# A change to a kernel

A Trainium2 kernel in raw Bass. Each change is traced through the code before it is run; then its result is given, and at the end why.

## The inputs

From the reference program:

~~~python
D_MODEL = 1024
BATCH = 1
SEQ = 512
DEPTH = 1
RET_HEADS = 4
RET_DK = 128
RET_DV = 128
RET_WIDTH = RET_HEADS * RET_DV
RET_CHUNK = 128
ROPE_BASE = 10000.0
DIFF_HEADS = 4
DIFF_DK = 64
DIFF_DV = 128
DIFF_WIDTH = DIFF_HEADS * DIFF_DV
Q_BLOCK = 128
MIX_WIDTH = RET_WIDTH + DIFF_WIDTH
COL_SIZES = (RET_HEADS * RET_DK, RET_HEADS * RET_DK, RET_WIDTH, RET_WIDTH,
             DIFF_HEADS * 2 * DIFF_DK, DIFF_HEADS * 2 * DIFF_DK, DIFF_WIDTH)
IN_COLS = sum(COL_SIZES)
COL_SPLITS = tuple(int(s) for s in np.cumsum(COL_SIZES)[:-1])
PEER_HEADS = 8
PEER_N_KEYS = 128
PEER_N_EXPERTS = PEER_N_KEYS * PEER_N_KEYS
PEER_D_QUERY = 256
PEER_D_HALF = PEER_D_QUERY // 2
PEER_TOPK = 16
PEER_TOKEN_CHUNK = 128
DEEPNORM_ALPHA = (2.0 * DEPTH) ** 0.25
DEEPNORM_BETA = (8.0 * DEPTH) ** -0.25
LN_EPS = 1e-5
kernel_name = "hymba_retnet_diffattn_peer_deepnorm"
_drawn_inputs = setup_inputs
def setup_inputs(seed: int = 0) -> dict:
    key = jax.random.key(seed)
    ks = jax.random.split(key, 24)
    nrm = lambda k, shape, s: jax.random.normal(k, shape, jnp.float32) * s
    L = DEPTH
    beta = DEEPNORM_BETA
    col_scale = jnp.concatenate([
        jnp.full((COL_SIZES[0] + COL_SIZES[1],), 1.0),
        jnp.full((COL_SIZES[2],), beta),
        jnp.full((COL_SIZES[3] + COL_SIZES[4] + COL_SIZES[5],), 1.0),
        jnp.full((COL_SIZES[6],), beta),
    ]).astype(jnp.float32)
    w_in = nrm(ks[1], (L, D_MODEL, IN_COLS), D_MODEL ** -0.5) * col_scale
    return {
        "x": nrm(ks[0], (BATCH, SEQ, D_MODEL), 1.0),
        "w_in": w_in,
        "ret_gn_g": 1.0 + nrm(ks[2], (L, RET_WIDTH), 0.02),
        "ret_gn_b": nrm(ks[3], (L, RET_WIDTH), 0.02),
        "diff_lambda_q1": nrm(ks[4], (L, DIFF_DK), 0.1),
        "diff_lambda_k1": nrm(ks[5], (L, DIFF_DK), 0.1),
        "diff_lambda_q2": nrm(ks[6], (L, DIFF_DK), 0.1),
        "diff_lambda_k2": nrm(ks[7], (L, DIFF_DK), 0.1),
        "diff_subln_g": 1.0 + nrm(ks[8], (L, DIFF_WIDTH), 0.02),
        "w_out": nrm(ks[9], (L, MIX_WIDTH, D_MODEL), MIX_WIDTH ** -0.5 * beta),
        "ln1_g": 1.0 + nrm(ks[10], (L, D_MODEL), 0.02),
        "ln1_b": nrm(ks[11], (L, D_MODEL), 0.02),
        "peer_w_query": nrm(ks[12], (L, D_MODEL, PEER_HEADS * PEER_D_QUERY), D_MODEL ** -0.5),
        "peer_sub_keys": nrm(ks[13], (L, PEER_HEADS, 2, PEER_N_KEYS, PEER_D_HALF), PEER_D_HALF ** -0.5),
        "peer_u": nrm(ks[14], (L, PEER_N_EXPERTS, D_MODEL), D_MODEL ** -0.5),
        "peer_v": nrm(ks[15], (L, PEER_N_EXPERTS, D_MODEL), beta),
        "ln2_g": 1.0 + nrm(ks[16], (L, D_MODEL), 0.02),
        "ln2_b": nrm(ks[17], (L, D_MODEL), 0.02),
    }
def setup_inputs(seed=0):
    import zlib
    import numpy as np
    out = dict(_drawn_inputs(seed))
    spreads = {}
    factors = {'ret_gn_g': 3.17, 'ret_gn_b': 3.066, 'diff_subln_g': 2.763, 'ln2_g': 2.856, 'ln2_b': 2.874}
    for name, (base, spread) in spreads.items():
        noise = np.random.default_rng([zlib.crc32(name.encode()), seed]).standard_normal(out[name].shape)
        drawn = base * np.exp(spread * noise) if base else spread * noise
        out[name] = __import__('jax').numpy.asarray(drawn.astype(out[name].dtype))
    for name, factor in factors.items():
        out[name] = (out[name] * factor).astype(out[name].dtype)
    return out
~~~

## The kernel

This version passes the check below. Parts that the changes do not touch are left out, as marked.

~~~python
import concourse.bass as bass
from concourse import mybir
from contextlib import ExitStack
fp32 = mybir.dt.float32
i32 = mybir.dt.int32
u32 = mybir.dt.uint32
ALU = mybir.AluOpType
ACT = mybir.ActivationFunctionType
AX = mybir.AxisListType
P = 128
S = 512
D = 1024
KD = D // P
NB = S // P
H = 4
HW = 512
DK = 64
HC = 16
PH = 8
TOPK = 16
E = PH * TOPK
ALPHA = 2.0 ** 0.25
LAMBDA_INIT = 0.8 - 0.6
EPS = 1e-5
LOWEST = -3.0e38
MASKED = -1.0e30
WAVES = [[0], [1, 2, 3]]
# ... lines 28 to 33 stand in the diff
def proj_fills():
    out = []
    for w, blocks in enumerate(WAVES):
        for g in range(WIN):
            if g in (DQ, DKK):
                out += [(w, g, h, "act") for h in (range(H) if w else [None])]
            else:
                out += [(w, g, b, "dve" if g in (RQ, RK, RG) else "act") for b in blocks]
    return out
FILLS = proj_fills()
def takes(n, who):
    return sum(f[3] == who for f in FILLS[:n])
def rots(n):
    return sum(f[1] in (RQ, RK) for f in FILLS[:n])
def gates(n):
# ... lines 49 to 54 stand in the diff
    with ctx:
        def sb(name, shape, dt=fp32):
            return ctx.enter_context(nc.sbuf_tensor(name, shape, dt))
        def sem(name):
            return ctx.enter_context(nc.semaphore(name))
        wt = sb("wt", [P, NW, KD, HW])
        actT = sb("actT", [P, KD, S])
        xs = sb("xs", [P, NB, D])
        qT = sb("qT", [P, H, 3 * P])
        kT = sb("kT", [P, H, S])
        rv = sb("rv", [P, NB, HW])
        swish = sb("swish", [P, 3, HW])
        dqT = sb("dqT", [P, H, 3 * P])
        dkT = sb("dkT", [P, H, S])
        dv = sb("dv", [P, NB, HW])
        keys = sb("keys", [P, HC, P])
        dec = sb("dec", [P, 2, HW])
        rp = sb("rp", [P, 2, NB, 64])
        lng = sb("lng", [P, 2, D])
        gn = sb("gn", [P, 3, HW])
        ident = sb("ident", [P, P])
        mask = sb("mask", [P, P])
        ring = sb("ring", [P, RING, D])
        attn = sb("attn", [P, 3 * HW])
        probs = attn[:, 0:2 * HW].rearrange("p (c n) -> p c n", c=2)
        aT = attn[:, 2 * HW:3 * HW]
        qq = attn[:, :].rearrange("p (i t) -> p i t", i=4)
        wide = sb("wide", [P, 4 * HW])
# ... lines 83 to 100 stand in the diff
        st = sb("st", [P, 4, 6])
        mv = sb("mv", [P, 4, 2])
        rstd = sb("rstd", [P, 4])
# ... lines 104 to 106 left out
        zsum = sb("zsum", [P, 2])
        rz = sb("rz", [P, 2])
        ssq = sb("ssq", [P, 4])
# ... lines 110 to 120 stand in the diff
        lam_landed = sem("lam_landed")
        ln1_landed = sem("ln1_landed")
        ln2_landed = sem("ln2_landed")
        keys_landed = sem("keys_landed")
        row_landed = [sem(f"row_landed{i}") for i in range(RING)]
# ... lines 126 to 137 left out
        keys_scored = sem("keys_scored")
# ... lines 139 to 142 left out
        a_taken = sem("a_taken")
        squares_ready = sem("squares_ready")
        mix_taken = sem("mix_taken")
# ... lines 146 to 155 stand in the diff
        ret_normed = sem("ret_normed")
        max_ready = sem("max_ready")
        a_ready = sem("a_ready")
# ... lines 159 to 167 stand in the diff
        dve_step = sem("dve_step")
        iota_ready = sem("iota_ready")
        staged = sem("staged")
# ... lines 171 to 176 left out
        def _(sp):
            def wait_used(w, i):
                if i < WIN:
                    sp.wait_ge(proj_ready, sum(f[:2] <= (w, i) for f in FILLS))
                elif i < WIN + WOUT:
                    sp.wait_ge(mixer_ready, 2 * WAVES[w][-1] + i - WIN + 1)
                else:
                    s = i - WIN - WOUT
                    sp.wait_ge(query_ready, (4 + 4 * (s + 1)) if w else s + 1)
            def load_w(w, i):
# ... lines 187 to 189 left out
                if i < WIN:
                    src = w_in[:, i * HW:(i + 1) * HW]
                elif i < WIN + WOUT:
                    src = w_out[:, (i - WIN) * HW:(i - WIN + 1) * HW]
                else:
                    j = i - WIN - WOUT
# ... lines 196 to 202 stand in the diff
            load_w(0, 1)
            for i, v in enumerate((lq1, lk1, lq2, lk2)):
                sp.dma_start(lam_in[:, i, :], v.partition_broadcast(P)).then_inc(lam_landed, 16)
            sp.dma_start(mask[:], mask_in).then_inc(tabs_landed, 16)
            sp.dma_start(dec[:], decay).then_inc(tabs_landed, 16)
            for i, v in enumerate((ret_gn_g, ret_gn_b, subln_g)):
# ... lines 209 to 214 stand in the diff
            load_w(0, 4)
            sp.dma_start(keys[:], keysT).then_inc(keys_landed, 16)
            for i in range(5, PER_WAVE):
# ... lines 218 to 220 left out
            sp.wait_ge(x1_ready, NB)
            for i, v in enumerate((ln2_g, ln2_b)):
                sp.dma_start(lng[:, i, :], v.partition_broadcast(P)).then_inc(ln2_landed, 16)
            for b in range(NB):
                sp.wait_ge(block_done, b + 1)
                sp.dma_start(out[b * P:(b + 1) * P, :], xs[:, b, :]).then_inc(stored, 16)
            sp.wait_ge(stored, 16 * NB)
# ... lines 228 to 250 stand in the diff
            fill = [0]
            def turn(n):
                pe.wait_ge(rot_ready, n + 1)
                if n:
                    pe.wait_ge(rot_taken, n)
                for h in range(H):
                    last = nc.tensor.transpose(W[:, 3, h * P:(h + 1) * P], work[:, h * P:(h + 1) * P], ident[:])
                last.then_inc(rot_turned, 1)
            def project(w, blocks):
                toks = slice(blocks[0] * P, (blocks[-1] + 1) * P)
                n_tok = len(blocks) * P
                turned = 0
                for g in range(WIN):
# ... lines 264 to 267 left out
                    for part in parts:
# ... lines 269 to 274 left out
                        if not wide_tile:
                            for k in range(KD):
                                last = nc.tensor.matmul(bank, actT[:, k, part * P:(part + 1) * P],
                                                        wt[:, slot, k, :], start=(k == 0), stop=(k == KD - 1))
                        else:
                            for h in (range(H) if part is None else [part]):
                                at = h * P if part is None else 0
                                for k in range(KD):
                                    last = nc.tensor.matmul(bank[:, at:at + n_tok], wt[:, slot, k, h * P:(h + 1) * P],
                                                            actT[:, k, toks], start=(k == 0), stop=(k == KD - 1))
                        last.then_inc(proj_ready, 1)
# ... lines 286 to 289 left out
            def retention(w, b):
                q = b - WAVES[w][0]
                for jb in range(b + 1):
# ... lines 293 to 302 left out
                    for h in range(H):
                        last = nc.tensor.matmul(W[:, jb % 2, h * P:(h + 1) * P], kT[:, h, jb * P:(jb + 1) * P],
                                                qT[:, h, q * P:(q + 1) * P], start=True, stop=True)
                    last.then_inc(ret_scored, 1)
# ... lines 307 to 309 left out
                for h in range(H):
                    for jb in range(b + 1):
                        last = nc.tensor.matmul(W[:, 2, h * P:(h + 1) * P], sT[:, jb, h * P:(h + 1) * P],
                                                rv[:, jb, h * P:(h + 1) * P], start=(jb == 0), stop=(jb == b))
                last.then_inc(ret_mixed, 1)
            def diff(w, b):
                q = b - WAVES[w][0]
                keys_n = (b + 1) * P
                def score(h):
                    if h:
                        pe.wait_ge(exps_ready, H * b + h)
                    for c in range(2):
                        last = nc.tensor.matmul(W[:, c, 0:keys_n], dqT[c * DK:(c + 1) * DK, h, q * P:(q + 1) * P],
                                                dkT[c * DK:(c + 1) * DK, h, 0:keys_n], start=True, stop=True)
                    last.then_inc(diff_scored, 1)
                score(0)
                for h in range(H):
# ... lines 327 to 332 left out
                    for kb in range(b + 1):
                        last = nc.tensor.transpose(W[:, 3, kb * P:(kb + 1) * P], probs[:, 0, kb * P:(kb + 1) * P], ident[:])
                    last.then_inc(a_turned, 1)
# ... lines 336 to 338 left out
                    for kb in range(b + 1):
                        last = nc.tensor.matmul(W[:, 2, h * P:(h + 1) * P], aT[:, kb * P:(kb + 1) * P],
                                                dv[:, kb, h * P:(h + 1) * P], start=(kb == 0), stop=(kb == b))
                last.then_inc(diff_mixed, 1)
            def mixer_out(w, b):
                pe.wait_ge(mix_ready, b + 1)
                for half in range(2):
                    for k in range(4):
                        c = 4 * half + k
                        last = nc.tensor.transpose(W[:, half, k * P:(k + 1) * P], work[:, c * P:(c + 1) * P], ident[:])
                    last.then_inc(mix_turned, 1)
                pe.wait_ge(mix_taken, 2 * (b + 1))
                for half in range(2):
                    slot, landed = wslot(w, WIN + half)
                    pe.wait_ge(w_landed[slot], landed)
                    for k in range(KD):
                        last = nc.tensor.matmul(W[:, 2 + half, :], mixT[:, k, :], wt[:, slot, k, :],
                                                start=(k == 0), stop=(k == KD - 1))
                    last.then_inc(mixer_ready, 1)
                pe.wait_ge(x1_ready, b + 1)
                for half in range(2):
                    for k in range(4):
                        c = 4 * half + k
                        last = nc.tensor.transpose(W[:, half, k * P:(k + 1) * P], xs[:, b, c * P:(c + 1) * P], ident[:])
                    last.then_inc(x1_turned, 1)
            def query(w, blocks):
                n_tok = len(blocks) * P
                toks = slice(blocks[0] * P, (blocks[-1] + 1) * P)
                pe.wait_ge(x1_taken, 2 * (blocks[-1] + 1))
                pe.wait_ge(keys_landed, 16)
                fq = 16 if w else 4
                for s in range(WQ):
                    slot, landed = wslot(w, WIN + WOUT + s)
                    pe.wait_ge(w_landed[slot], landed)
                    for i in range(4):
# ... lines 374 to 376 left out
                        dst = W[:, 2 + n % 2, 0:n_tok] if w else W[:, 2 + n % 2, i * P:(i + 1) * P]
                        for k in range(KD):
                            last = nc.tensor.matmul(dst, wt[:, slot, k, i * P:(i + 1) * P], actT[:, k, toks],
                                                    start=(k == 0), stop=(k == KD - 1))
                        if w or i == 3:
                            last.then_inc(query_ready, 1)
# ... lines 383 to 406 stand in the diff
            def take_rotated(w):
                n = rotated[0]
                f = [f for f in FILLS if f[1] in (RQ, RK)][n]
                act.wait_ge(rot_turned, n + 1)
                b = f[2]
                q = b - WAVES[w][0]
                dst = qT[:, :, q * P:(q + 1) * P] if f[1] == RQ else kT[:, :, b * P:(b + 1) * P]
                nc.scalar.activation(dst, W[:, 3, :].rearrange("p (h t) -> p h t", h=H), ACT.Copy).then_inc(rot_taken, 1)
                rotated[0] += 1
            rotated = [0]
            def project(w, blocks):
                n_tok = len(blocks) * P
                toks = slice(blocks[0] * P, (blocks[-1] + 1) * P)
                for f in [f for f in FILLS if f[0] == w]:
# ... lines 421 to 423 left out
                    if g == RG:
# ... lines 425 to 427 left out
                        nc.scalar.activation(work[:, HW:2 * HW], bank, ACT.Tanh, scale=0.5).then_inc(tanh_ready, 1)
                    elif g not in (RQ, RK):
# ... lines 430 to 440 left out
                        nc.scalar.activation(dst, src, ACT.Copy).then_inc(proj_taken_act, 1)
# ... lines 442 to 444 left out
            def attention(w, b):
                keys_n = (b + 1) * P
                for h in range(H):
# ... lines 448 to 451 left out
                    for c in range(2):
                        last = nc.scalar.activation(probs[:, c, 0:keys_n], W[:, c, 0:keys_n], ACT.Exp,
                                                    bias=nmax[:, c:c + 1], scale=DK ** -0.5, accum_out=zsum[:, c:c + 1])
                    last.then_inc(exps_ready, 1)
                    act.wait_ge(a_turned, n + 1)
                    nc.scalar.activation(aT[:, 0:keys_n], W[:, 3, 0:keys_n], ACT.Copy).then_inc(a_taken, 1)
                act.wait_ge(diff_mixed, b + 1)
                for h in range(H):
                    last = nc.scalar.activation(probs[:, 1, h * P:(h + 1) * P], W[:, 2, h * P:(h + 1) * P], ACT.Square,
                                                accum_out=ssq[:, h:h + 1])
                last.then_inc(squares_ready, 1)
                for half in range(2):
                    act.wait_ge(mix_turned, 2 * b + half + 1)
                    nc.scalar.activation(mixT[:, 4 * half:4 * half + 4, :],
                                         W[:, half, :].rearrange("p (k t) -> p k t", k=4), ACT.Copy).then_inc(mix_taken, 1)
                for half in range(2):
                    act.wait_ge(x1_turned, 2 * b + half + 1)
                    nc.scalar.activation(actT[:, 4 * half:4 * half + 4, b * P:(b + 1) * P],
                                         W[:, half, :].rearrange("p (k t) -> p k t", k=4), ACT.Copy).then_inc(x1_taken, 1)
            def query(w, blocks):
                n_tok = len(blocks) * P
                for n in range(4, 20) if w else range(4):
                    act.wait_ge(query_ready, n + 1)
                    if w and n % 4 == 0 and n > 4:
                        act.wait_ge(keys_scored, 4 + (n // 4 - 1) * 3)
                    if not w and n:
                        act.wait_ge(keys_scored, n)
                    src = W[:, 2 + n % 2, :]
                    if w:
                        dst, src = qq[:, n % 4, 0:n_tok], src[:, 0:n_tok]
# ... lines 482 to 518 stand in the diff
            token_to_psum(1)
# ... lines 520 to 534 stand in the diff
            def link(ins):
                steps[0] += 1
                ins.then_inc(dve_step, 1)
                dve.wait_ge(dve_step, steps[0])
# ... lines 539 to 578 stand in the diff
                link(TS(y.bitcast(i32), t.bitcast(i32), -1.0, float(0x5F3759DF), ALU.mult, ALU.add))
                for step in range(3):
                    link(TT(out=t, in0=y, in1=y, op=ALU.mult))
                    link(TT(out=t, in0=t, in1=v, op=ALU.mult))
                    link(TS(t, t, -0.5, 1.5, ALU.mult, ALU.add))
                    link(TT(out=v if step == 2 else y, in0=y, in1=t, op=ALU.mult))
            def normalise(b, src, gain_bias):
                for half in range(2):
                    link(nc.vector.bn_stats(st[:, half, :], src[:, half * HW:(half + 1) * HW]))
                link(nc.vector.bn_aggr(mv[:, 0, :], st[:, 0:2, :].rearrange("p a b -> p (a b)")))
                link(TS(rstd[:, 0:1], mv[:, 0, 1:2], EPS, None, ALU.add))
                inverse_root(1)
                link(TS(xs[:, b, :], src, mv[:, 0, 0:1], rstd[:, 0:1], ALU.subtract, ALU.mult))
# ... lines 592 to 600 stand in the diff
                src = W[:, n % 3, :].rearrange("p (h n) -> p h n", h=H)
                a = work[:, 0:HW].rearrange("p (h n) -> p h n", h=H)
                t = work[:, HW:2 * HW].rearrange("p (h n) -> p h n", h=H)
                cos = rp[:, 0, b, :].unsqueeze(1).to_broadcast([P, H, 64])
                sin = rp[:, 1, b, :].unsqueeze(1).to_broadcast([P, H, 64])
# ... lines 606 to 608 left out
                link(TT(out=a[:, :, 0:64], in0=src[:, :, 0:64], in1=cos, op=ALU.mult))
                link(TT(out=a[:, :, 64:P], in0=src[:, :, 64:P], in1=cos, op=ALU.mult))
                link(TT(out=t[:, :, 0:64], in0=src[:, :, 64:P], in1=sin, op=ALU.mult))
                TT(out=t[:, :, 64:P], in0=src[:, :, 0:64], in1=sin, op=ALU.mult).then_inc(proj_taken_dve, 1)
                dve.wait_ge(proj_taken_dve, takes(n + 1, "dve"))
                link(TT(out=a[:, :, 0:64], in0=a[:, :, 0:64], in1=t[:, :, 0:64], op=ALU.subtract))
                TT(out=a[:, :, 64:P], in0=a[:, :, 64:P], in1=t[:, :, 64:P], op=ALU.add).then_inc(rot_ready, 1)
            def swish_gate(n):
                w, b = FILLS[n][0], FILLS[n][2]
                dve.wait_ge(tanh_ready, gates(n) + 1)
                STT(out=swish[:, b - WAVES[w][0], :], in0=work[:, HW:2 * HW], scalar=1.0, in1=W[:, n % 3, :],
                    op0=ALU.add, op1=ALU.mult).then_inc(proj_taken_dve, 1)
            def fills_of(w, g):
                return [n for n, f in enumerate(FILLS) if f[0] == w and f[1] == g]
            def decay_scores(b):
                for jb in range(b + 1):
                    off = b - jb
                    dve.wait_ge(ret_scored, tiles_before(b) + jb + 1)
                    if off < 2:
                        TT(out=sT[:, jb, :], in0=W[:, jb % 2, :], in1=dec[:, off, :], op=ALU.mult).then_inc(ret_decayed, 1)
                    else:
                        for h in range(H):
                            ins = STT(out=sT[:, jb, h * P:(h + 1) * P], in0=W[:, jb % 2, h * P:(h + 1) * P],
                                      scalar=decay_far[h] ** (off - 1), in1=dec[:, 1, h * P:(h + 1) * P],
                                      op0=ALU.mult, op1=ALU.mult)
                        ins.then_inc(ret_decayed, 1)
            def retention_norm(w, b):
# ... lines 636 to 642 left out
                for h in range(H):
                    ins = TS(work[:, h * P:(h + 1) * P], W[:, 2, h * P:(h + 1) * P], mv[:, h, 0:1], rstd[:, h:h + 1],
                             ALU.subtract, ALU.mult)
                    if h == H - 1:
                        ins.then_inc(ret_normed, 1)
# ... lines 648 to 651 left out
            def softmax_max(b, h):
# ... lines 653 to 657 left out
                TS(nmax[:], smax[:], -DK ** -0.5, None, ALU.mult).then_inc(max_ready, 1)
            def softmax_join(b, h):
# ... lines 660 to 664 left out
                STT(out=probs[:, 0, 0:keys_n], in0=probs[:, 0, 0:keys_n], scalar=rz[:, 0:1], in1=probs[:, 1, 0:keys_n],
                    op0=ALU.mult, op1=ALU.add).then_inc(a_ready, 1)
            def diff_norm(b):
                dve.wait_ge(squares_ready, b + 1)
                link(TS(rstd[:], ssq[:], 1.0 / P, EPS, ALU.mult, ALU.add))
                inverse_root(H)
                for h in range(H):
                    ins = STT(out=work[:, HW + h * P:HW + (h + 1) * P], in0=W[:, 2, h * P:(h + 1) * P],
                              scalar=rstd[:, h:h + 1], in1=gn[:, 2, h * P:(h + 1) * P], op0=ALU.mult, op1=ALU.mult)
                ins.then_inc(mix_ready, 1)
            def ln1(b):
                dve.wait_ge(mixer_ready, 2 * (b + 1))
# ... lines 677 to 737 stand in the diff
            nc.vector.reduce_sum(lam[:, 0:2], lam_v[:, :, 0, :], AX.X).then_inc(lam_dots_ready, 1)
            dve.wait_ge(lam_exp_ready, 1)
            link(TT(out=lam[:, 1:2], in0=lam[:, 3:4], in1=lam[:, 2:3], op=ALU.subtract))
            link(TS(lam[:, 0:1], lam[:, 1:2], -LAMBDA_INIT, None, ALU.add))
            dve.wait_ge(tabs_landed, 5 * 16)
            link(TS(gn[:, 0:2, :], gn[:, 0:2, :], 0.5, None, ALU.mult))
            link(TS(gn[:, 2, :], gn[:, 2, :], 1.0 - LAMBDA_INIT, None, ALU.mult))
# ... lines 745 to 752 left out
                softmax_join(0, h)
            diff_norm(0)
            dve.wait_ge(x_landed, 16)
# ... lines 756 to 784 stand in the diff
            g = 0
            for b in (2, 3):
                decay_scores(b)
                sums(0, g, g + 1)
                retention_norm(1, b)
                sums(0, g + 1, g + 2)
                g += 2
# ... lines 792 to 821 stand in the diff
    i = np.arange(P)
    rel = (i[None, :] - i[:, None])[:, None, :]
    near = np.where(rel >= 0, np.exp(np.maximum(rel, 0) * log_g[None, :, None]), 0.0)
    far = np.exp((rel + P) * log_g[None, :, None])
    decay = (np.stack([near, far], axis=1) * P ** -0.5).reshape(P, 2, HW)
    ang = np.arange(S)[:, None] * (10000.0 ** (-np.arange(64) / 64.0))[None, :]
# ... lines 828 to 830 left out
    return {"decay": decay.astype(f), "rope": rope.astype(f), "ident_in": np.eye(P, dtype=f),
            "mask_in": mask.astype(f)}, [float(v) for v in np.exp(P * log_g)]
INPUTS = ["x", "xT", "w_in", "ret_gn_g", "ret_gn_b", "diff_lambda_q1", "diff_lambda_k1", "diff_lambda_q2",
# ... lines 834 to 854 left out
~~~

## The check

Each version is built for the chip and then run in the instruction-level simulator with its race detector on. The run must end, and the outputs must be finite and agree with the reference within bounds. A version can fail by a data race, a semaphore race, a deadlock, NaN or inf, wrong values, a read of memory that it has not written, or a refusal by the build. The simulator fills memory that was never written with NaN and refuses most reads of bytes that still belong to an earlier tile.

## Change 1, to the kernel above

~~~diff
--- before.py
+++ after.py
@@ -28,6 +28,8 @@
 NW = 2
 RING = 8
 GROUPS = E // RING
+QUARTER = GROUPS // 4
+PE_ROWS = [[], [1, 3, 5, 7], [1, 3, 5, 7], [1, 3, 5, 7]]
 RQ, RK, RV, RG, DQ, DKK, DV = range(7)
 WIN, WOUT, WQ = 7, 2, 4
 PER_WAVE = WIN + WOUT + WQ
@@ -49,6 +51,10 @@
     return sum(f[1] == RG for f in FILLS[:n])
 def tiles_before(b):
     return b * (b + 1) // 2
+def dve_rows(b):
+    return [r for r in range(RING) if r not in PE_ROWS[b]]
+def diags_before(b):
+    return GROUPS * sum(len(PE_ROWS[i]) for i in range(b))
 def build(nc, x, xT, w_in, ret_gn_g, ret_gn_b, lq1, lk1, lq2, lk2, subln_g, w_out, ln1_g, ln1_b,
           w_query, keysT, peer_u, peer_v, ln2_g, ln2_b, decay, rope, ident_in, mask_in, decay_far, out):
     ctx = ExitStack()
@@ -83,18 +89,22 @@
         sT = wide[:, :].rearrange("p (j n) -> p j n", j=NB)
         mixT = wide[:, 0:D].rearrange("p (k t) -> p k t", k=KD)
         work = sb("work", [P, 2 * HW])
-        best_v = sb("best_v", [P, 3, HC, TOPK])
-        best_i = sb("best_i", [P, 3, HC, TOPK], u32)
+        best_v = sb("best_v", [P, 4, TOPK])
+        best_i = sb("best_i", [P, 4, TOPK], u32)
+        cand = sb("cand", [P, 2 * TOPK * TOPK])
         spare = sb("spare", [P, P])
-        top_v = sb("top_v", [P, PH, TOPK])
-        top_p = sb("top_p", [P, PH, TOPK], u32)
-        half_f = sb("half_f", [P, HC, TOPK])
-        pos_f = sb("pos_f", [P, E])
-        sel = sb("sel", [P, 2, E])
+        top_v = sb("top_v", [P, 2, TOPK])
+        top_p = sb("top_p", [P, 2 * TOPK], u32)
+        half_f = sb("half_f", [P, 4, TOPK])
+        pos_u = sb("pos_u", [P, 2 * TOPK], u32)
+        pos_f = sb("pos_f", [P, 2 * TOPK])
+        sel = sb("sel", [P, 2, 2 * TOPK])
         iota_i = sb("iota_i", [P, TOPK], i32)
         iota_f = sb("iota_f", [P, TOPK])
-        idx = sb("idx", [P, 2, E], i32)
-        gate = sb("gate", [P, 2, E])
+        idx = sb("idx", [P, NB, E], i32)
+        gate = sb("gate", [P, NB, E])
+        gexp = sb("gexp", [P, E])
+        diag = sb("diag", [P, max(map(len, PE_ROWS)), P])
         stage = sb("stage", [P, 2, RING], i32)
         hid = sb("hid", [P, E])
         wgt = sb("wgt", [P, E])
@@ -110,11 +120,14 @@
         lam_in = sb("lam_in", [P, 4, DK])
         lam = sb("lam", [P, 4])
         gsum = sb("gsum", [P, PH])
+        scores = {1: rv[:].rearrange("p b n -> p (b n)"), 2: kT[:].rearrange("p h n -> p (h n)"),
+                  3: dkT[:].rearrange("p h n -> p (h n)")}
         W = ctx.enter_context(nc.psum_tensor("W", [P, 4, HW], fp32))
         X = ctx.enter_context(nc.psum_tensor("X", [P, D], fp32))
         ACC = ctx.enter_context(nc.psum_tensor("ACC", [P, D], fp32))
         w_landed = [sem(f"w_landed{i}") for i in range(NW)]
         xT_landed = sem("xT_landed")
+        xT_rest_landed = sem("xT_rest_landed")
         x_landed = sem("x_landed")
         rope_landed = sem("rope_landed")
         tabs_landed = sem("tabs_landed")
@@ -146,10 +159,12 @@
         x1_taken = sem("x1_taken")
         query_taken = sem("query_taken")
         token_in_psum = sem("token_in_psum")
-        sum_started = sem("sum_started")
         gelu_ready = sem("gelu_ready")
         gate_exp_ready = sem("gate_exp_ready")
+        scores_stored = sem("scores_stored")
+        diag_ready = sem("diag_ready")
         lam_exp_ready = sem("lam_exp_ready")
+        diag_tick = sem("diag_slot_checked")
         proj_taken_dve = sem("proj_taken_dve")
         rot_ready = sem("rot_ready")
         ret_decayed = sem("ret_decayed")
@@ -159,9 +174,8 @@
         mix_ready = sem("mix_ready")
         x1_ready = sem("x1_ready")
         scores_taken = sem("scores_taken")
-        gate_in_ready = sem("gate_in_ready")
         experts_ready = sem("experts_ready")
-        row_used = sem("row_used")
+        slot_used = [sem(f"slot_used{i}") for i in range(RING)]
         weights_ready = sem("weights_ready")
         block_done = sem("block_done")
         lam_dots_ready = sem("lam_dots_ready")
@@ -196,7 +210,8 @@
                     src = w_query[:, j * HW:(j + 1) * HW]
                 src = src.rearrange("(k p) n -> p k n", p=P)
                 sp.dma_start(wt[:, n % NW, :, :], src).then_inc(w_landed[n % NW], 16)
-            sp.dma_start(actT[:], xT.rearrange("(k p) t -> p k t", p=P)).then_inc(xT_landed, 16)
+            xT_k = xT.rearrange("(k p) t -> p k t", p=P)
+            sp.dma_start(actT[:, :, 0:P], xT_k[:, :, 0:P]).then_inc(xT_landed, 16)
             load_w(0, 0)
             sp.dma_start(rp[:], rope.rearrange("c (b p) n -> p c b n", p=P)).then_inc(rope_landed, 16)
             sp.dma_start(ident[:], ident_in).then_inc(rope_landed, 16)
@@ -209,6 +224,7 @@
                 sp.dma_start(gn[:, i, :], v.partition_broadcast(P)).then_inc(tabs_landed, 16)
             load_w(0, 2)
             sp.dma_start(xs[:], x.rearrange("(b p) d -> p b d", p=P)).then_inc(x_landed, 16)
+            sp.dma_start(actT[:, :, P:S], xT_k[:, :, P:S]).then_inc(xT_rest_landed, 16)
             load_w(0, 3)
             for i, v in enumerate((ln1_g, ln1_b)):
                 sp.dma_start(lng[:, i, :], v.partition_broadcast(P)).then_inc(ln1_landed, 16)
@@ -228,23 +244,24 @@
         @block.gpsimd
         def _(pool):
             nc.gpsimd.iota(iota_i[:], pattern=[[1, TOPK]], base=0, channel_multiplier=0).then_inc(iota_ready, 1)
+            for r in range(RING):
+                nc.gpsimd.sem_inc(slot_used[r], 1)
             for b in range(NB):
-                pool.wait_ge(experts_ready, b + 1)
                 for ph, table in enumerate((peer_u, peer_v)):
-                    at = (2 * b + ph) * E
-                    with pool.Fori(0, GROUPS // 2) as i:
-                        for odd in range(2):
-                            pool.wait_ge(row_used, i * 2 * RING + odd * RING + at + 1)
+                    before = (2 * b + ph) * GROUPS
+                    with pool.Fori(0, 4) as quarter:
+                        pool.wait_ge(experts_ready, quarter + 4 * b + 1)
+                        for j in range(QUARTER):
                             nc.gpsimd.tensor_copy(
-                                stage[:, odd, :], idx[:, b % 2, bass.ds(i * 2 * RING + odd * RING, RING)]
+                                stage[:, j % 2, :], idx[:, b, bass.ds(quarter * QUARTER * RING + j * RING, RING)]
                             ).then_inc(staged, 1)
-                            pool.wait_ge(staged, i * 2 + odd + 1 + (2 * b + ph) * GROUPS)
+                            pool.wait_ge(staged, quarter * QUARTER + j + 1 + before)
                             for r in range(RING):
-                                pool.wait_ge(row_used, i * 2 * RING + odd * RING + r + at + 1)
+                                pool.wait_ge(slot_used[r], quarter * QUARTER + j + 1 + before)
                                 nc.gpsimd.sem_inc(staged_tick, 1)
                                 pool.indirect_dma_start(
                                     out=ring[:, r, :], out_offset=None, in_=table,
-                                    in_offset=bass.IndirectOffsetOnAxis(ap=stage[:, odd, r:r + 1], axis=0),
+                                    in_offset=bass.IndirectOffsetOnAxis(ap=stage[:, j % 2, r:r + 1], axis=0),
                                 ).then_inc(row_landed[r], 16)
         @block.tensor
         def _(pe):
@@ -383,24 +400,45 @@
                     pe.wait_ge(query_taken, (4 + 4 * (s + 1)) if w else s + 1)
                     for j in range(len(blocks)):
                         n = (4 if w else 0) + s * len(blocks) + j
-                        if n - (4 if w else 0) >= 2:
+                        if n >= 2 and not w:
                             pe.wait_ge(scores_taken, n - 1)
+                        if w and n - 4 >= 2:
+                            pe.wait_ge(scores_stored, n - 4 - 1)
                         for i in range(4):
                             last = nc.tensor.matmul(W[:, n % 2, i * P:(i + 1) * P], qq[:, i, j * P:(j + 1) * P],
                                                     keys[:, 4 * s + i, :], start=True, stop=True)
                         last.then_inc(keys_scored, 1)
+            def add_rows(b):
+                rows = PE_ROWS[b]
+                def group(i, start, stop):
+                    for m, r in enumerate(rows):
+                        pe.wait_ge(row_landed[r], i * 16 + 16 * ((2 * b + 1) * GROUPS + 1))
+                        pe.wait_ge(diag_ready, i * len(rows) + m + 1 + diags_before(b))
+                        for half in range(2):
+                            last = nc.tensor.matmul(
+                                ACC[:, half * HW:(half + 1) * HW], diag[:, m, :], ring[:, r, half * HW:(half + 1) * HW],
+                                start=start and m == 0, stop=stop and m == len(rows) - 1)
+                        last.then_inc(slot_used[r], 1)
+                if b > 1:
+                    pe.wait_ge(block_done, b)
+                group(0, True, False)
+                with pe.Fori(1, GROUPS - 1) as i:
+                    group(i, False, False)
+                group(GROUPS - 1, False, True)
             pe.wait_ge(xT_landed, 16)
             pe.wait_ge(rope_landed, 32)
             for w, blocks in enumerate(WAVES):
                 if w:
                     pe.wait_ge(scores_taken, 4)
-                    pe.wait_ge(experts_ready, 1)
+                    pe.wait_ge(xT_rest_landed, 16)
                 project(w, blocks)
                 for b in blocks:
                     retention(w, b)
                     diff(w, b)
                     mixer_out(w, b)
                 query(w, blocks)
+            for b in range(1, NB):
+                add_rows(b)
         @block.scalar
         def _(act):
             fill = [0]
@@ -482,37 +520,46 @@
                     else:
                         dst, src = qq[:, :, 0:P], src.rearrange("p (i t) -> p i t", i=4)
                     nc.scalar.activation(dst, src, ACT.Copy).then_inc(query_taken, 1)
-            def gate_exp(b):
-                act.wait_ge(gate_in_ready, b + 1)
-                nc.scalar.activation(gate[:, b % 2, :], pos_f[:], ACT.Exp).then_inc(gate_exp_ready, 1)
+                    if w and n % 4 == 3:
+                        s = n // 4 - 1
+                        for j, b in enumerate(blocks):
+                            m = 3 * s + j
+                            act.wait_ge(keys_scored, 4 + m + 1)
+                            nc.scalar.activation(scores[b][:, s * HW:(s + 1) * HW], W[:, (4 + m) % 2, :],
+                                                 ACT.Copy).then_inc(scores_stored, 1)
             def token_to_psum(b):
                 act.wait_ge(x1_ready, b + 1)
                 if b:
-                    act.wait_ge(row_used, RING + (2 * b - 1) * E)
+                    act.wait_ge(slot_used[RING - 1], (2 * b - 1) * GROUPS + 1)
                 for half in range(2):
                     last = nc.scalar.activation(X[:, half * HW:(half + 1) * HW], xs[:, b, half * HW:(half + 1) * HW],
                                                 ACT.Copy)
                 last.then_inc(token_in_psum, 1)
-            def start_sum(b):
+            def gelu(b):
+                act.wait_ge(experts_ready, 4 * b + 4)
                 if b:
-                    act.wait_ge(block_done, b)
-                for half in range(2):
-                    last = nc.scalar.activation(ACC[:, half * HW:(half + 1) * HW], xs[:, b, half * HW:(half + 1) * HW],
-                                                ACT.Copy, scale=ALPHA)
-                last.then_inc(sum_started, 1)
-            def gelu(b):
-                act.wait_ge(row_used, RING + (2 * b + 1) * E)
+                    act.wait_ge(weights_ready, b)
+                nc.scalar.activation(gexp[:], gate[:, b, :], ACT.Exp).then_inc(gate_exp_ready, 1)
+                act.wait_ge(slot_used[RING - 1], (2 * b + 1) * GROUPS + 1)
                 if b:
-                    act.wait_ge(row_used, RING + 2 * b * E)
+                    act.wait_ge(slot_used[dve_rows(b - 1)[-1]], 2 * b * GROUPS + 1)
+                    if PE_ROWS[b - 1]:
+                        act.wait_ge(diag_ready, diags_before(b))
                 nc.scalar.activation(wgt[:], hid[:], ACT.Gelu).then_inc(gelu_ready, 1)
+            def diagonals(b):
+                act.wait_ge(weights_ready, b + 1)
+                with act.Fori(0, GROUPS) as i:
+                    for m, r in enumerate(PE_ROWS[b]):
+                        act.wait_ge(slot_used[r], i + (2 * b + 1) * GROUPS + 1)
+                        nc.scalar.sem_inc(diag_tick, 1)
+                        nc.scalar.activation(diag[:, m, :], ident[:], ACT.Copy,
+                                             scale=wgt[:, bass.ds(i * RING + r, 1)]).then_inc(diag_ready, 1)
             act.wait_ge(lam_dots_ready, 1)
             nc.scalar.activation(lam[:, 2:4], lam[:, 0:2], ACT.Exp).then_inc(lam_exp_ready, 1)
             project(0, WAVES[0])
             attention(0, 0)
             token_to_psum(0)
-            start_sum(0)
             query(0, WAVES[0])
-            gate_exp(0)
             project(1, WAVES[1])
             attention(1, 1)
             gelu(0)
@@ -520,15 +567,11 @@
             attention(1, 2)
             attention(1, 3)
             query(1, WAVES[1])
-            gate_exp(1)
-            start_sum(1)
             for b in range(1, NB):
-                if b + 1 < NB:
-                    gate_exp(b + 1)
                 gelu(b)
                 if b + 1 < NB:
                     token_to_psum(b + 1)
-                    start_sum(b + 1)
+                diagonals(b)
         @block.vector
         def _(dve):
             steps = [0]
@@ -539,40 +582,44 @@
             TT = nc.vector.tensor_tensor
             TS = nc.vector.tensor_scalar
             STT = nc.vector.scalar_tensor_tensor
+            def per_group(lo, hi, rows, one):
+                if hi - lo == 1:
+                    for r in rows:
+                        one(lo, r)
+                else:
+                    with dve.Fori(lo, hi) as i:
+                        for r in rows:
+                            one(i, r)
             def dots(b, lo, hi):
                 def one(i, r):
                     dve.wait_ge(row_landed[r], i * 16 + 16 * (2 * b * GROUPS + 1))
                     STT(out=ring[:, r, :], in0=ring[:, r, :], scalar=1.0, in1=X[:], op0=ALU.mult, op1=ALU.mult,
-                        accum_out=hid[:, bass.ds(i * RING + r, 1)]).then_inc(row_used, 1)
+                        accum_out=hid[:, bass.ds(i * RING + r, 1)]).then_inc(slot_used[r], 1)
                 if lo == 0:
                     dve.wait_ge(token_in_psum, b + 1)
-                    if b:
-                        dve.wait_ge(weights_ready, b)
-                if hi - lo == 1:
-                    for r in range(RING):
-                        one(lo, r)
-                else:
-                    with dve.Fori(lo, hi) as i:
-                        for r in range(RING):
-                            one(i, r)
+                per_group(lo, hi, range(RING), one)
             def sums(b, lo, hi):
+                rows = dve_rows(b)
                 def one(i, r):
+                    m = rows.index(r)
                     dve.wait_ge(row_landed[r], i * 16 + 16 * ((2 * b + 1) * GROUPS + 1))
-                    dve.wait_ge(row_used, i * RING + r + RING + (2 * b + 1) * E)
-                    STT(out=ACC[:], in0=ring[:, r, :], scalar=wgt[:, bass.ds(i * RING + r, 1)], in1=ACC[:],
-                        op0=ALU.mult, op1=ALU.add).then_inc(row_used, 1)
-                if hi - lo == 1:
-                    for r in range(RING):
-                        one(lo, r)
-                else:
-                    with dve.Fori(lo, hi) as i:
-                        for r in range(RING):
-                            one(i, r)
+                    if m:
+                        dve.wait_ge(slot_used[rows[m - 1]], i + (2 * b + 1) * GROUPS + 2)
+                    else:
+                        dve.wait_ge(slot_used[rows[-1]], i + (2 * b + 1) * GROUPS + 1)
+                    STT(out=xs[:, b, :], in0=ring[:, r, :], scalar=wgt[:, bass.ds(i * RING + r, 1)], in1=xs[:, b, :],
+                        op0=ALU.mult, op1=ALU.add).then_inc(slot_used[r], 1)
+                per_group(lo, hi, rows, one)
             def weights(b):
+                dve.wait_ge(gate_exp_ready, b + 1)
+                g = gexp[:].rearrange("p (h k) -> p h k", h=PH)
+                link(nc.vector.reduce_sum(gsum[:], g, AX.X))
+                link(nc.vector.reciprocal(gsum[:], gsum[:]))
+                link(TT(out=g, in0=g, in1=gsum[:].unsqueeze(2).to_broadcast([P, PH, TOPK]), op=ALU.mult))
+                link(TS(xs[:, b, :], xs[:, b, :], ALPHA, None, ALU.mult))
                 dve.wait_ge(gelu_ready, b + 1)
-                TT(out=wgt[:], in0=wgt[:], in1=gate[:, b % 2, :], op=ALU.mult).then_inc(weights_ready, 1)
+                TT(out=wgt[:], in0=wgt[:], in1=gexp[:], op=ALU.mult).then_inc(weights_ready, 1)
                 dve.wait_ge(weights_ready, b + 1)
-                dve.wait_ge(sum_started, b + 1)
             def inverse_root(n):
                 v, y, t = rstd[:, 0:n], root[:, 0, 0:n], root[:, 1, 0:n]
                 link(TS(t.bitcast(i32), v.bitcast(i32), 1, None, ALU.arith_shift_right))
@@ -592,9 +639,12 @@
                 link(TT(out=xs[:, b, :], in0=xs[:, b, :], in1=gain_bias[:, 0, :], op=ALU.mult))
                 return TT(out=xs[:, b, :], in0=xs[:, b, :], in1=gain_bias[:, 1, :], op=ALU.add)
             def finish(b):
-                dve.wait_ge(row_used, RING + (2 * b + 2) * E)
+                dve.wait_ge(slot_used[dve_rows(b)[-1]], (2 * b + 2) * GROUPS + 1)
+                if PE_ROWS[b]:
+                    dve.wait_ge(slot_used[PE_ROWS[b][-1]], (2 * b + 2) * GROUPS + 1)
+                    link(TT(out=xs[:, b, :], in0=xs[:, b, :], in1=ACC[:], op=ALU.add))
                 dve.wait_ge(ln2_landed, 32)
-                normalise(b, ACC[:], lng).then_inc(block_done, 1)
+                normalise(b, xs[:, b, :], lng).then_inc(block_done, 1)
             proj = [f for f in enumerate(FILLS)]
             def rotary(n):
                 b = FILLS[n][2]
@@ -677,61 +727,53 @@
                 link(STT(out=xs[:, b, :], in0=xs[:, b, :], scalar=ALPHA, in1=W[:, 2:4, :].rearrange("p a n -> p (a n)"),
                          op0=ALU.mult, op1=ALU.add))
                 normalise(b, xs[:, b, :], lng).then_inc(x1_ready, 1)
-            def best_keys(w, s, j):
-                n = (4 if w else 0) + s * len(WAVES[w]) + j
-                dve.wait_ge(keys_scored, n + 1)
+            def retrieve(b, s):
+                if b == 0:
+                    dve.wait_ge(keys_scored, s + 1)
+                    tile = W[:, s % 2, :]
+                else:
+                    dve.wait_ge(scores_stored, 3 * s + b)
+                    tile = scores[b][:, s * HW:(s + 1) * HW]
                 for i in range(4):
-                    sc = W[:, n % 2, i * P:(i + 1) * P]
-                    v, ix = best_v[:, j, 4 * s + i, :], best_i[:, j, 4 * s + i, :]
+                    sc = tile[:, i * P:(i + 1) * P]
+                    v, ix = best_v[:, i, :], best_i[:, i, :]
                     link(nc.vector.max(v[:, 0:8], sc))
                     link(nc.vector.max_index(ix[:, 0:8], v[:, 0:8], sc))
-                    ins = nc.vector.match_replace(spare[:], v[:, 0:8], sc, LOWEST)
-                    link(ins)
-                    if i == 3:
-                        nc.vector.sem_inc(scores_taken, 1)
+                    link(nc.vector.match_replace(spare[:], v[:, 0:8], sc, LOWEST))
                     link(nc.vector.max(v[:, 8:16], spare[:]))
                     link(nc.vector.max_index(ix[:, 8:16], v[:, 8:16], spare[:]))
-            def best_experts(w, b):
-                j = b - WAVES[w][0]
-                v = best_v[:, j, :, :].rearrange("p (h c) k -> p h c k", c=2)
-                cand = wide[:].rearrange("p (h a b) -> p h a b", h=PH, a=TOPK)
-                link(TT(out=cand, in0=v[:, :, 0, :].unsqueeze(3).to_broadcast([P, PH, TOPK, TOPK]),
-                        in1=v[:, :, 1, :].unsqueeze(2).to_broadcast([P, PH, TOPK, TOPK]), op=ALU.add))
-                for h in range(PH):
-                    c = wide[:, h * 256:(h + 1) * 256]
+                if b == 0:
+                    nc.vector.sem_inc(scores_taken, 1)
+                v = best_v[:].rearrange("p (h c) k -> p h c k", c=2)
+                link(TT(out=cand[:].rearrange("p (h a b) -> p h a b", h=2, a=TOPK),
+                        in0=v[:, :, 0, :].unsqueeze(3).to_broadcast([P, 2, TOPK, TOPK]),
+                        in1=v[:, :, 1, :].unsqueeze(2).to_broadcast([P, 2, TOPK, TOPK]), op=ALU.add))
+                for h in range(2):
+                    c, tp = cand[:, h * 256:(h + 1) * 256], top_p[:, h * TOPK:(h + 1) * TOPK]
                     link(nc.vector.max(top_v[:, h, 0:8], c))
-                    link(nc.vector.max_index(top_p[:, h, 0:8], top_v[:, h, 0:8], c))
+                    link(nc.vector.max_index(tp[:, 0:8], top_v[:, h, 0:8], c))
                     link(nc.vector.match_replace(c, top_v[:, h, 0:8], c, LOWEST))
                     link(nc.vector.max(top_v[:, h, 8:16], c))
-                    link(nc.vector.max_index(top_p[:, h, 8:16], top_v[:, h, 8:16], c))
-                link(nc.vector.tensor_copy(half_f[:], best_i[:, j, :, :]))
+                    link(nc.vector.max_index(tp[:, 8:16], top_v[:, h, 8:16], c))
+                link(nc.vector.tensor_copy(half_f[:], best_i[:]))
                 i_f = half_f[:].rearrange("p (h c) k -> p h c k", c=2)
-                onehot = wide[:].rearrange("p (e a) -> p e a", a=TOPK)
-                pick = wide[:].rearrange("p (h k a) -> p h k a", h=PH, k=TOPK)
-                top_pf = top_p[:].rearrange("p h k -> p (h k)")
-                if b == 0:
-                    dve.wait_ge(iota_ready, 1)
-                    link(nc.vector.tensor_copy(iota_f[:], iota_i[:]))
+                onehot = cand[:].rearrange("p (e a) -> p e a", a=TOPK)
+                pick = cand[:].rearrange("p (h k a) -> p h k a", h=2, k=TOPK)
+                n = 2 * TOPK
                 for c, (op, arg) in enumerate(((ALU.logical_shift_right, 4), (ALU.bitwise_and, 15))):
-                    link(TS(spare[:].bitcast(u32), top_pf, arg, None, op))
-                    link(nc.vector.tensor_copy(pos_f[:], spare[:].bitcast(u32)))
-                    link(TT(out=onehot, in0=pos_f[:].unsqueeze(2).to_broadcast([P, E, TOPK]),
-                            in1=iota_f[:].unsqueeze(1).to_broadcast([P, E, TOPK]), op=ALU.is_equal))
-                    link(TT(out=pick, in0=pick, in1=i_f[:, :, c, :].unsqueeze(2).to_broadcast([P, PH, TOPK, TOPK]),
+                    link(TS(pos_u[:], top_p[:], arg, None, op))
+                    link(nc.vector.tensor_copy(pos_f[:], pos_u[:]))
+                    link(TT(out=onehot, in0=pos_f[:].unsqueeze(2).to_broadcast([P, n, TOPK]),
+                            in1=iota_f[:].unsqueeze(1).to_broadcast([P, n, TOPK]), op=ALU.is_equal))
+                    link(TT(out=pick, in0=pick, in1=i_f[:, :, c, :].unsqueeze(2).to_broadcast([P, 2, TOPK, TOPK]),
                             op=ALU.mult))
                     link(nc.vector.reduce_sum(sel[:, c, :], onehot, AX.X))
-                if b >= 2:
-                    dve.wait_ge(staged, (2 * (b - 2) + 2) * GROUPS)
-                STT(out=idx[:, b % 2, :], in0=sel[:, 0, :], scalar=float(P), in1=sel[:, 1, :],
+                link(TT(out=gate[:, b, s * n:(s + 1) * n].rearrange("p (h k) -> p h k", h=2), in0=top_v[:],
+                        in1=top_v[:, :, 0:1].to_broadcast([P, 2, TOPK]), op=ALU.subtract))
+                STT(out=idx[:, b, s * n:(s + 1) * n], in0=sel[:, 0, :], scalar=float(P), in1=sel[:, 1, :],
                     op0=ALU.mult, op1=ALU.add).then_inc(experts_ready, 1)
-                TT(out=pos_f[:].rearrange("p (h k) -> p h k", h=PH), in0=top_v[:],
-                   in1=top_v[:, :, 0:1].to_broadcast([P, PH, TOPK]), op=ALU.subtract).then_inc(gate_in_ready, 1)
-                dve.wait_ge(gate_exp_ready, b + 1)
-                g = gate[:, b % 2, :].rearrange("p (h k) -> p h k", h=PH)
-                link(nc.vector.reduce_sum(gsum[:], g, AX.X))
-                link(nc.vector.reciprocal(gsum[:], gsum[:]))
-                link(TT(out=g, in0=g, in1=gsum[:].unsqueeze(2).to_broadcast([P, PH, TOPK]), op=ALU.mult))
-            nc.vector.sem_inc(row_used, RING)
+            dve.wait_ge(iota_ready, 1)
+            link(nc.vector.tensor_copy(iota_f[:], iota_i[:]))
             dve.wait_ge(lam_landed, 64)
             lam_v = lam_in[:].rearrange("p (a b) n -> p a b n", b=2)
             link(TT(out=lam_v[:, :, 0, :], in0=lam_v[:, :, 0, :], in1=lam_v[:, :, 1, :], op=ALU.mult))
@@ -756,29 +798,28 @@
             dve.wait_ge(ln1_landed, 32)
             ln1(0)
             for s in range(WQ):
-                best_keys(0, s, 0)
-            best_experts(0, 0)
-            g = 0
+                retrieve(0, s)
+                if s:
+                    dots(0, s - 1, s)
+            g = 3
             for n in fills_of(1, RQ) + fills_of(1, RK):
                 rotary(n)
                 dots(0, g, g + 1)
                 g += 1
             for n in fills_of(1, RG):
                 swish_gate(n)
-                dots(0, g, g + 1)
-                g += 1
+            dots(0, g, g + 1)
             decay_scores(1)
-            dots(0, g, g + 1)
+            dots(0, g + 1, g + 2)
             retention_norm(1, 1)
-            dots(0, g + 1, g + 2)
-            g += 2
+            dots(0, g + 2, g + 3)
+            g += 3
             for h in range(H):
                 softmax_max(1, h)
                 softmax_join(1, h)
-                if h < 3:
-                    dots(0, g, g + 1)
-                    g += 1
-            dots(0, g, GROUPS)
+                dots(0, g, g + 1)
+                g += 1
+            assert g == GROUPS
             diff_norm(1)
             ln1(1)
             weights(0)
@@ -792,30 +833,33 @@
                 for h in range(H):
                     softmax_max(b, h)
                     softmax_join(b, h)
-                    if h % 2:
-                        sums(0, g, g + 1)
-                        g += 1
+                    sums(0, g, g + 1)
+                    g += 1
                 diff_norm(b)
                 sums(0, g, g + 1)
+                g += 1
                 ln1(b)
-                g += 1
-            for s in range(WQ):
-                for j in range(3):
-                    best_keys(1, s, j)
-                    if (s * 3 + j) % 2 and g < GROUPS:
-                        sums(0, g, g + 1)
-                        g += 1
-            assert g == GROUPS
-            best_experts(1, 1)
+            sums(0, g, GROUPS)
+            retrieve(1, 0)
+            dots(1, 0, 1)
             finish(0)
+            dots(1, 1, 2)
+            for s in range(1, 4):
+                retrieve(1, s)
+                dots(1, 4 * s - 2, 4 * s)
+                dots(1, 4 * s, 4 * s + 2)
+            dots(1, 14, GROUPS)
             for b in range(1, NB):
-                dots(b, 0, 4)
+                weights(b)
+                for s in range(4):
+                    sums(b, 4 * s, 4 * s + 4)
+                    if b + 1 < NB:
+                        retrieve(b + 1, s)
                 if b + 1 < NB:
-                    best_experts(1, b + 1)
-                dots(b, 4, GROUPS)
-                weights(b)
-                sums(b, 0, GROUPS)
+                    dots(b + 1, 0, 1)
                 finish(b)
+                if b + 1 < NB:
+                    dots(b + 1, 1, GROUPS)
 def constants():
     import numpy as np
     log_g = np.log1p(-(2.0 ** (-5.0 - np.arange(H))))
~~~

### Trace

1. The hunks, in order.
 - Constants: `QUARTER` = 16 // 4 = 4; `PE_ROWS` gives rows 1, 3, 5, 7 of blocks 1 to 3 to TensorE; helpers `dve_rows`, `diags_before`.
 - Buffers: the retrieval buffers shrink to one quarter (2 heads); `cand`, `pos_u`, `gexp`, `diag` are new; `idx` and `gate` get NB slots; `scores` aliases `rv`, `kT`, `dkT`.
 - Semaphores: `row_used` becomes `slot_used[r]`; `scores_stored`, `diag_ready`, `diag_tick`, `xT_rest_landed` are new; `sum_started` and `gate_in_ready` go.
 - SP: xT is loaded in two pieces.
 - Pool: gathers run by quarters.
 - PE: score waits change; `add_rows` accumulates into ACC.
 - ACT: stores scores, reworks `gelu`, adds `diagonals`, drops `start_sum`.
 - DVE: `per_group`, sums into `xs`, `weights`, `finish`, `retrieve`, and a new schedule.

2. Space. The old retrieval set is 3072+3072+512+512+1024+512+1024+1024+1024 = 11776 bytes per partition. The new one is 256+256+2048+128+128+256+128+128+256+2048+2048+512+2048 = 10240. SBUF use falls. PSUM is unchanged: W 4 banks, X 2, ACC 2.

3. Split xT. `actT[:, :, 0:P]` feeds project(0); columns P:S land under `xT_rest_landed`, and PE waits `pe.wait_ge(xT_rest_landed, 16)` before project(1). ACT overwrites block b of actT only after `x1_turned`, which PE raises after project. Block 0's overwrite is disjoint from the late DMA. If the removed `experts_ready` wait guarded `wide`, which the old retrieval used as scratch, that is no longer needed: the scratch is now `cand`.

4. Pool. Does dropping the wait before `stage` is rewritten let a copy hit indices in use? For group g, the copy writes `stage[:, j % 2, :]`, last used by group g-2. Issuing group g-1 required `slot_used[r]` >= g for every r. With the initial 1 this means groups 0 to g-2 were consumed, hence landed. For g = 2: slot_used >= 2, so group 0 is done. QUARTER is even, so parity carries over. The question closes on `pool.wait_ge(slot_used[r], ...)`.
 Quarter q reads idx columns 32q to 32q+31; `retrieve(b, s)` writes columns 32s to 32s+31. Waiting for `quarter + 4 * b + 1` matches experts_ready after retrieve(b, q). For b=1, quarter 0: 5.

5. Retrieval feed. In wave 1, scoring tile m = 3s+j goes to bank m%2 (n = 4+m); from m=2, PE waits `scores_stored` >= m-1, so tile m-2 has been copied. ACT copies at n = 7, 11, 15, 19, waiting keys_scored >= 4+m+1. For m=2 PE needs one store, which ACT makes after tile 0; no cycle. DVE waits 3s+b, which is m+1 with j = b-1. Last: s=3, b=3 gives 12, the total.
 Are the aliases free? `rv`, `kT` and `dkT` are last read by PE in block 3, before query's scoring raises `keys_scored`, on which ACT waits. Each holds 2048 fp32, filled by four 512-wide slices. In wave 0, `scores_taken` rises after the linked reads of all four `sc`.

6. DVE schedule, block 0. dots groups 0, 1, 2 follow retrieve(0,1..3). Then g=3: six rotary trips reach 9; groups 9, 10, 11 follow; g=12, and four heads reach 16, meeting the assert. sums: 2+4+1 = 7 per block, 14 in all, then `sums(0, g, GROUPS)` does 14 and 15. dots(1): 0; 1; 2–5; 6–9; 10–13; 14–15. Each dots uses a quarter already retrieved: groups 4, 5 follow retrieve(1,1), groups 12, 13 follow retrieve(1,3). No starvation.

7. Accumulating into `xs`. `weights(b)` scales xs by ALPHA through link. Have all readers of the unscaled xs finished? token_to_psum(b) precedes dots(b) via `token_in_psum`; PE's x1 transposes precede scoring, which retrieve(b) waited for. That closes.
 In `sums`, each STT waits for its predecessor: for b=1, rows [0,2,4,6], i=0, row 0 waits slot_used[6] >= 49 (dots complete); row 2 waits slot_used[0] >= 50; at i=1 row 0 waits slot_used[6] >= 50. Both SBUF inputs start at partition 0, so the Trainium skill's VectorE hang rule on differing quadrants is not engaged.

8. `hid` and `wgt`. dots(1) overwrites hid; the removed weights_ready wait is covered since weights(0), earlier on DVE, waited on `gelu_ready`, and dots(b+1) follows weights(b) too. gelu(2) overwrites wgt after slot_used[6] >= 65 (sums(1) ended) and diag_ready >= 64 (all scale reads ended). slot_used[7] >= 81 says dots(2) ended, VectorE's queue being strict FIFO. `gexp` is rewritten only after weights_ready >= b; gate precedes experts_ready by a link.

9. PE rows. add_rows(1), group 0: row_landed >= 16*49 = 784, namely 32 landings for block 0, 16 for dots(1), and the first v row. Middle i=7: 16*56. Last i=15: 16*64 = 1024. diag_ready for i=15, m=3 is 64, and block 2 starts at 65. Is `diag[:, m]` overwritten while read? `diagonals` at i waits slot_used[r] >= i+49; at i=1 that is 50, which PE's second-half matmul supplies. At i=0, 49 comes from dots. TensorE completes matmuls in order, so the increment covers both halves.
 Each half occupies one ACC bank; start is set once per half at group 0, m=0, and stop at group 15, m=3. By the Trainium skill's PSUM zero-region rule, each start clears only its own bank, so neither sum loses its bits. Each output is 512 fp32, exactly one bank.

10. finish and cycles. finish(1) waits slot_used[6] and slot_used[7] >= 65, then adds ACC. dots(2,0,1) sits in front and raises both further. Could that increment stand in for PE's? Its row lands only after pool saw slot_used[7] >= 65, so the PE increment came first. Does dots(2,0,1) block PE? add_rows(1) needs only rows and diagonals; add_rows(2) waits `block_done` >= 2, which finish(1) gives without PE's next block. ACT runs token_to_psum(2) before diagonals(1); it waits slot_used[7] >= 49, already met by dots(1), so DVE gets its token. gelu(2) follows diagonals(1), which PE drains. No cycle.

11. Mixed increments on `slot_used[r]`. Pool's initial 1 is waited on by pool before the first gather, so every consumer follows it. DVE and PE increments alternate by phase, separated by pool's wait and the landing. `diag_tick` is never waited on, so extra increments on it satisfy nothing.

12. Legality. `nc.scalar.activation(diag..., ident..., ACT.Copy, scale=wgt[:, bass.ds(...)])` takes a per-partition SBUF scale; the Trainium skill's ScalarE page allows pointer scales. ACT's first read of ident follows PE's `rope_landed` wait transitively. The only operand in this form is new and fp32; no printed line forbids a register offset. GpSimd touches no PSUM, and finish's add has one PSUM input.

13. Weighing. Counts, slots and banks agree on first, middle and last trips, with no cycle. The riskiest new access is ACT rewriting `diag[:, m, :]` while PE may be reading it; `act.wait_ge(slot_used[r], i + (2 * b + 1) * GROUPS + 1)` closes it. The residual doubt is how the builder takes the register-offset scale. The forecast is a pass.

Verdict before the run: it passes the check (chance of passing: 82 in 100).

### Result

The version passed the check.

## Why change 1 passed

A near version was refused by the build:

~~~text
AssertionError: ran out of SBUF while allocating tensor lam_in (dt.float32[128, 4, 64]); need 1024B, have 848B (base=228496, top=229344)
  line 896, in kernel: build(nc, *aps, decay_far, out)
  line 120, in build: lam_in = sb("lam_in", [P, 4, DK])
  line 63, in sb: return ctx.enter_context(nc.sbuf_tensor(name, shape, dt))
~~~

From that version to this one:

~~~diff
--- before.py
+++ after.py
@@ -105,5 +105,5 @@
         gate = sb("gate", [P, NB, E])
         gexp = sb("gexp", [P, E])
-        diag = sb("diag", [P, RING, P])
+        diag = sb("diag", [P, max(map(len, PE_ROWS)), P])
         stage = sb("stage", [P, 2, RING], i32)
         hid = sb("hid", [P, E])
@@ -417,5 +417,5 @@
                         for half in range(2):
                             last = nc.tensor.matmul(
-                                ACC[:, half * HW:(half + 1) * HW], diag[:, r, :], ring[:, r, half * HW:(half + 1) * HW],
+                                ACC[:, half * HW:(half + 1) * HW], diag[:, m, :], ring[:, r, half * HW:(half + 1) * HW],
                                 start=start and m == 0, stop=stop and m == len(rows) - 1)
                         last.then_inc(slot_used[r], 1)
@@ -550,8 +550,8 @@
                 act.wait_ge(weights_ready, b + 1)
                 with act.Fori(0, GROUPS) as i:
-                    for r in PE_ROWS[b]:
+                    for m, r in enumerate(PE_ROWS[b]):
                         act.wait_ge(slot_used[r], i + (2 * b + 1) * GROUPS + 1)
                         nc.scalar.sem_inc(diag_tick, 1)
-                        nc.scalar.activation(diag[:, r, :], ident[:], ACT.Copy,
+                        nc.scalar.activation(diag[:, m, :], ident[:], ACT.Copy,
                                              scale=wgt[:, bass.ds(i * RING + r, 1)]).then_inc(diag_ready, 1)
             act.wait_ge(lam_dots_ready, 1)
~~~

The version could most easily have broken on SBUF space, at `diag = sb("diag", [P, max(map(len, PE_ROWS)), P])`. The longest list in `PE_ROWS` has 4 entries, so `diag` costs 4 × 128 × 4 = 2048 bytes per partition. The changed buffers then total 10240 bytes against 11776 before, so use falls by 1536.

The near version had `[P, RING, P]`, 8 planes or 4096 bytes, half of them never used, because TensorE takes only rows 1, 3, 5 and 7. Its total is 12288, which is 512 above the kernel before the change. The message shows the effect: `lam_in` needs 1024 bytes and 848 remain. With 2048 bytes back, 2896 remain there, enough for `lam_in`, `lam` and `gsum` (1024 + 16 + 32).

The rule is the allocator's limit, and it comes from the message (top=229344). The smaller buffer stays right because writer and reader both use the compact index: `diag[:, m, :]` in `diagonals` and in `add_rows`, while `ring[:, r, ...]` and `slot_used[r]` keep r. Rewriting plane m waits on `slot_used[r]`, which the second-half matmul on that plane raises.

The trace in hindsight. The forecast was right. Step 2 decided it: its sums, 11776 and 10240, recount correctly, and its 2048 for `diag` is exactly what the near version exceeded. Step 9's counts also hold: 16*49 = 784 for the first landing, 64 for the last `diag_ready` of block 1, and 50 before plane m is rewritten at i=1. Step 13 ranked the rewriting of `diag[:, m, :]` as riskiest; the near version broke on the size of that same buffer. Step 3's purpose for the removed `experts_ready` wait, that it "guarded `wide`", is a guess. The result settles step 13's residual doubt for the checker: the build took the register-offset scale on the activation. It settles nothing about the chip.

To carry over. When a change adds a buffer indexed by a subset of ring rows in a nearly full SBUF, add up the bytes with the size actually allocated, and check that writer and reader both use the compact index while semaphores and ring slots keep the row number.
